# A change to a kernel

A Trainium2 kernel in Tile for eight cores. Each change is traced through the code before it is run; then its result is given, and at the end why.

## The inputs

From the reference program:

~~~python
D_MODEL = 1024
BATCH = 1
SEQ = 256
DEPTH = 1
HEAD_DIM = 64
N_FOX_HEADS = D_MODEL // 128
N_DIFF_HEADS = D_MODEL // 256
DIFF_V_DIM = 2 * HEAD_DIM
FOX_WIDTH = N_FOX_HEADS * HEAD_DIM
DIFF_QK_WIDTH = N_DIFF_HEADS * 2 * HEAD_DIM
DIFF_WIDTH = N_DIFF_HEADS * DIFF_V_DIM
MIX_WIDTH = FOX_WIDTH + DIFF_WIDTH
FOX_Q0 = 0
FOX_K0 = FOX_Q0 + FOX_WIDTH
FOX_V0 = FOX_K0 + FOX_WIDTH
FOX_F0 = FOX_V0 + FOX_WIDTH
DIFF_Q0 = FOX_F0 + N_FOX_HEADS
DIFF_K0 = DIFF_Q0 + DIFF_QK_WIDTH
DIFF_V0 = DIFF_K0 + DIFF_QK_WIDTH
IN_WIDTH = DIFF_V0 + DIFF_WIDTH
BLOCK_Q = 128
NUM_BUCKETS = 32
MAX_DISTANCE = 128
N_EXPERTS = 32
TOP_K = 4
D_FF = D_MODEL
SWIGLU_ALPHA = 1.702
SWIGLU_LIMIT = 7.0
MOE_BLOCK = 256
PLE_DIM = 256
NORM_EPS = 1e-6
NEG_INF = -1e30
kernel_name = 'hybrid_fox_diffattn_moe_ple'
_drawn_inputs = setup_float32
def setup_float32(seed: int = 0) -> dict:
    key = jax.random.key(0)
    ks = jax.random.split(key, 26)
    f32 = jnp.float32
    nrm = lambda k, shape, s: jax.random.normal(k, shape, f32) * s
    gain = lambda k, shape: 1.0 + 0.02 * jax.random.normal(k, shape, f32)
    return {
        'x': nrm(ks[0], (BATCH, SEQ, D_MODEL), 1.0),
        'p': nrm(ks[1], (DEPTH, BATCH, SEQ, PLE_DIM), 1.0),
        'rel_bias': nrm(ks[2], (NUM_BUCKETS, N_DIFF_HEADS), 0.3),
        'g_attn': gain(ks[3], (DEPTH, D_MODEL)),
        'w_in': nrm(ks[4], (DEPTH, D_MODEL, IN_WIDTH), D_MODEL ** -0.5),
        'b_f': 3.0 + 0.5 * jax.random.normal(ks[5], (DEPTH, N_FOX_HEADS), f32),
        'g_fox_q': gain(ks[6], (DEPTH, HEAD_DIM)),
        'g_fox_k': gain(ks[7], (DEPTH, HEAD_DIM)),
        'g_diff_q': gain(ks[8], (DEPTH, HEAD_DIM)),
        'g_diff_k': gain(ks[9], (DEPTH, HEAD_DIM)),
        'lambda_q1': nrm(ks[10], (DEPTH, HEAD_DIM), 0.1),
        'lambda_k1': nrm(ks[11], (DEPTH, HEAD_DIM), 0.1),
        'lambda_q2': nrm(ks[12], (DEPTH, HEAD_DIM), 0.1),
        'lambda_k2': nrm(ks[13], (DEPTH, HEAD_DIM), 0.1),
        'g_subln': gain(ks[14], (DEPTH, DIFF_V_DIM)),
        'w_out': nrm(ks[15], (DEPTH, MIX_WIDTH, D_MODEL), MIX_WIDTH ** -0.5),
        'g_mlp': gain(ks[16], (DEPTH, D_MODEL)),
        'w_router': nrm(ks[17], (DEPTH, D_MODEL, N_EXPERTS), D_MODEL ** -0.5),
        'b_router': nrm(ks[18], (DEPTH, N_EXPERTS), 0.01),
        'w1': nrm(ks[19], (DEPTH, N_EXPERTS, D_MODEL, 2 * D_FF), D_MODEL ** -0.5),
        'b1': nrm(ks[20], (DEPTH, N_EXPERTS, 2 * D_FF), 0.01),
        'w2': nrm(ks[21], (DEPTH, N_EXPERTS, D_FF, D_MODEL), D_FF ** -0.5),
        'b2': nrm(ks[22], (DEPTH, N_EXPERTS, D_MODEL), 0.01),
        'g_ple': gain(ks[23], (DEPTH, D_MODEL)),
        'w_ple_gate': nrm(ks[24], (DEPTH, D_MODEL, D_MODEL), D_MODEL ** -0.5),
        'w_ple_proj': nrm(ks[25], (DEPTH, PLE_DIM, D_MODEL), PLE_DIM ** -0.5),
    }
def setup_float32(seed=0):
    import zlib
    import numpy as np
    out = dict(_drawn_inputs(seed))
    spreads = {}
    factors = {'g_fox_q': 5.014,
     'g_fox_k': 5.149,
     'lambda_q1': 6.816,
     'g_subln': 2.746,
     'b1': 8.0,
     'b2': 8.0,
     'g_ple': 200.0,
     'b_router': 2.892}
    for name, (base, spread) in spreads.items():
        noise = np.random.default_rng([zlib.crc32(name.encode()), seed]).standard_normal(out[name].shape)
        drawn = base * np.exp(spread * noise) if base else spread * noise
        out[name] = __import__('jax').numpy.asarray(drawn.astype(out[name].dtype))
    for name, factor in factors.items():
        out[name] = (out[name] * factor).astype(out[name].dtype)
    return out
def setup_inputs():
    return {k: jnp.asarray(v).astype(jnp.bfloat16) for k, v in setup_float32(0).items()}
~~~

## The kernel

This version passes the check below. Parts that the changes do not touch are left out, as marked.

~~~python
import math
import ml_dtypes
import numpy as np
import concourse.bass as bass
from concourse import mybir
BF = mybir.dt.bfloat16
F32 = mybir.dt.float32
I32 = mybir.dt.int32
ACT = mybir.ActivationFunctionType
ALU = mybir.AluOpType
AX = mybir.AxisListType
EX = ("core_a", "core_b", "hbm")
# ... lines 13 to 15 left out
W_BUFS = 14
# ... lines 17 to 33 left out
def _consts():
    i = np.arange(128)
    ident = np.eye(128)
    anti = np.eye(128)[::-1]
    mask = np.where(i[None, :] <= i[:, None], 0.0, NEG)
    su = (i[:, None] < i[None, :]).astype(np.float64)
    ones = np.ones((128, 128))
    iota = np.tile(np.arange(256)[None, :], (128, 1)).astype(np.float64)
    si = np.zeros((128, 2, 32))
# ... lines 43 to 59 left out
def kernel(tc, ins, outs):
    nc = tc.nc
    V, A, T, G, SP = nc.vector, nc.scalar, nc.tensor, nc.gpsimd, nc.sync
    PSUM = bass.MemoryType.PSUM
    out = outs[0]
    x, p_in, w_in = ins["x"][0], ins["p"][0, 0], ins["w_in"][0]
    w_out, w_rt = ins["w_out"][0], ins["w_router"][0]
    w1, b1, w2, b2 = ins["w1"][0], ins["b1"][0], ins["w2"][0], ins["b2"][0]
# ... lines 68 to 71 left out
    sp_pid = SP.partition_id()
    g_pid = G.partition_id()
# ... lines 74 to 76 left out
    A.preload_act_table_set("natural_log_exp_and_others")
    import contextlib
    st = contextlib.ExitStack()
    with st:
        cst = st.enter_context(tc.sbuf_pool(name="cst", bufs=1))
        wst = st.enter_context(tc.sbuf_pool(name="wst", bufs=W_BUFS))
        dr = st.enter_context(tc.tile_pool(name="dr", bufs=1, space=bass.MemoryType.DRAM))
        st.enter_context(tc.manual_schedule())
# ... lines 85 to 91 stand in the diff
        onesf = cst.tile([128, 128], F32, name="onesf")
        VT = cst.tile([128, 32], F32, name="VT")
        b1g = cst.tile([128, 32], F32, name="b1g")
        b1l = cst.tile([128, 32], F32, name="b1l")
        b2s = cst.tile([4, 1024], BF, name="b2s")
        pp = cst.tile([128, 256], F32, name="pp")
        br_t = cst.tile([128, 32], BF, name="br_t")
        epst = cst.tile([128, 1], F32, name="epst")
        wpj = cst.tile([128, 2, 1024], BF, name="wpj")
        p_sb = cst.tile([32, 256], BF, name="p_sb")
        ident = ck[:, 0:128]
        anti = ck[:, 128:256]
        maskc = ck[:, 256:384]
        su = ck[:, 384:512]
        ones = ck[:, 512:640]
        iota = ck[:, 640:896]
        si = ck[:, 896:960].rearrange("p (a o) -> p a o", a=2)
        blk = ck[:, 960:1088]
        oh = ck[0:33, 1088:1472]
        def rsqrt(dst, src, tmp, scale):
            A.activation(tmp, src, ACT.Ln, bias=epst[:], scale=scale)
            A.activation(dst, tmp, ACT.Exp, scale=-0.5)
        with tc.sbuf_pool(name="at", bufs=1) as at:
            wi = at.tile([128, 8, 577], BF, name="wi")
# ... lines 116 to 119 left out
            VR = at.tile([32, 128], BF, name="VR")
            rel = at.tile([33, 1], BF, name="rel")
            bf_t = at.tile([128, 1], BF, name="bf_t")
# ... lines 123 to 127 left out
            UO = at.tile([128, 256], F32, name="UO")
            V.memset(zz[:], 0.0)
            V.memset(rel[32:33, :], 1.0)
            V.memset(VR[:], 1.25)
            V.memset(epst[:], EPS)
            V.memset(onesf[:], 1.0)
            V.memset(UO[:, 128:256], 1.0)
            bd = at.tile([128, 128], BF, name="bd")
            V.memset(bd[:], 0.0)
            for i in range(2):
                V.memset(bd[i * 64:(i + 1) * 64, i * 64:(i + 1) * 64], 1.0)
            for a in range(2):
                V.memset(pk[a][:, 97:98], 0.0)
# ... lines 141 to 146 stand in the diff
            G.dma_start(out=bf_t[:], in_=ins["b_f"][0, bass.ds(g_pid, 1)].partition_broadcast(128))
            for i, nm in enumerate(("lambda_q1", "lambda_k1", "lambda_q2", "lambda_k2")):
                G.dma_start(out=lams[:, i, :], in_=ins[nm][:, :])
            G.dma_start(out=VR[20:21, 64:128], in_=ins["g_subln"][:, bass.ds((g_pid % 2) * 64, 64)])
            G.dma_start(out=VR[21:22, :], in_=ins["g_mlp"][:, bass.ds(g_pid * 128, 128)])
            for a in range(2):
                SP.dma_start(out=x_sb[:, a, :], in_=x[a * 128:(a + 1) * 128, :])
# ... lines 154 to 158 left out
                (320, 64, sp_pid * 64 + 512),
                (384, 64, sp_pid * 64 + 1024),
                (448, 64, sp_pid * 64 + 2568),
                (512, 64, sp_d * 128 + 2632 - sp_h * 64),
# ... lines 163 to 176 stand in the diff
                s1 = w1[e].rearrange("(k p) n -> p k n", p=128)
                for j in range(4):
                    t = wst.tile([128, 2, 2048], BF, name="wt")
                    for i in range(2):
                        stream.append(SP.dma_start(out=t[:, i, :], in_=s1[:, 2 * j + i, :]))
                    w1t[e, j] = t
                s2 = w2[e].rearrange("(k p) n -> p k n", p=128)
                for j in range(2):
                    t = wst.tile([128, 4, 1024], BF, name="wt")
# ... lines 186 to 199 stand in the diff
            junk = at.tile([128, 1024], BF, name="junk")
            lnt = at.tile([128, 2], F32, name="lnt")
            rx = at.tile([128, 2], F32, name="rx")
            erow = at.tile([1, 256], BF, name="erow")
# ... lines 204 to 206 left out
            xh = at.tile([128, 8, 256], BF, name="xh")
            xl = at.tile([128, 8, 256], BF, name="xl")
# ... lines 209 to 213 left out
            bff = at.tile([128, 1], F32, name="bff")
            sq = [at.tile([128, 256], BF, name=f"sq{c}") for c in range(3)]
            rr = [at.tile([128, 256], F32, name=f"rr{c}") for c in range(3)]
            lf = at.tile([128, 2], F32, name="lf")
            fa = at.tile([128, 2], F32, name="fa")
            fqT = at.tile([65, 256], F32, name="fqT")
            fkT = at.tile([65, 256], F32, name="fkT")
            dqT = at.tile([128, 256], F32, name="dqT")
            dkT = at.tile([128, 256], F32, name="dkT")
            lamn = at.tile([128, 1], F32, name="lamn")
            gqf = at.tile([128, 1], F32, name="gqf")
            gqd = at.tile([128, 1], F32, name="gqd")
# ... lines 226 to 229 left out
            nm = [at.tile([128, 3], F32, name=f"nm{a}") for a in range(2)]
# ... lines 231 to 237 left out
            with tc.tile_pool(name="ps1", bufs=1, space=PSUM) as ps1, \
                    tc.collective(replica_groups=GROUPS, shared_outs=[MX[0][:], MX[1][:]], sems=2) as cc:
# ... lines 240 to 243 left out
                PT = [bank() for _ in range(3)]
# ... lines 245 to 259 left out
                for k in range(8):
                    if k % 2:
                        V.tensor_scalar(xh[:, k, :], xt[1][:, k // 2, :], ga[:, k:k + 1], None, op0=ALU.mult)
                    else:
                        A.activation(xh[:, k, :], xt[0][:, k // 2, :], ACT.Copy, scale=ga[:, k:k + 1])
                V.tensor_copy(rbrow[:], rbp)
                V.tensor_copy(xoc[:], x_sb[:, :, bass.ds(v_pid * 128, 128)])
                for k in range(8):
                    V.scalar_tensor_tensor(xl[:, k, :], xt[k % 2][:, k // 2, :], ga[:, k:k + 1], xh[:, k, :], op0=ALU.mult, op1=ALU.subtract)
                V.memset(fqT[64:65, :], 1.0)
                G.dma_start(out=rb_d[:], in_=rbrow[:])
                G.dma_start(out=H[:], in_=_hankel(rb_d[:]))
                G.dma_start(out=wr_b[:], in_=w_rt[:, :])
                G.dma_start(out=BR[:], in_=b1.rearrange("e (f n) -> (e f) n", n=256))
                G.dma_start(out=br_t[:], in_=ins["b_router"][0].partition_broadcast(128))
                G.dma_start(out=b2s[:], in_=b2[:, :])
                pv_ = p_in.rearrange("(a s t) d -> s a t d", a=2, s=8)
                for a in range(2):
                    G.dma_start(out=p_sb[a * 16:(a + 1) * 16, :], in_=pv_[bass.ds(g_pid, 1), a].rearrange("s t d -> (s t) d"))
# ... lines 279 to 289 stand in the diff
                def fproj(a):
                    for k in range(8):
                        T.matmul(tiny[:, 400 + a:401 + a], xh[:, k, a * 128:(a + 1) * 128], wi[:, k, 576:577], start=k == 0, stop=k == 7)
                def norm(c):
                    A.activation(sq[c][:], PT[c][:, 0:256], ACT.Square)
                    T.matmul(PT[c][:, 256:512], bd[:], sq[c][:], start=True, stop=False)
# ... lines 296 to 327 stand in the diff
                    sl = slice(a * 128, (a + 1) * 128)
                    for j in range(2):
                        js = slice(j * 64, (j + 1) * 64)
                        SS[a][j] = s = bank()[:, 0:ke]
                        T.matmul(s, dqT[js, sl], dkT[js, 0:ke], start=True, stop=False)
                        T.matmul(s, anti, H[:, 256 - ke:256], start=False, stop=True)
                def sfox(a):
                    ke = 128 * (a + 1)
                    sl = slice(a * 128, (a + 1) * 128)
                    SS[a][2] = s = bank()[:, 0:ke]
                    T.matmul(s, fqT[:, sl], fkT[:, 0:ke], start=True, stop=False)
                    T.matmul(s[:, sl], ident, maskc, start=False, stop=True)
                def soft(a, i):
                    V.tensor_reduce(nm[a][:, i:i + 1], SS[a][i], axis=AX.X, op=ALU.max, negate=True)
                    A.activation(E[a][:, i, :], SS[a][i], ACT.Exp, bias=nm[a][:, i:i + 1], accum_out=sm[a][:, i:i + 1])
                def comb(a):
                    V.reciprocal(rs[a][:, 0:2], sm[a][:, 0:2])
                    V.scalar_tensor_tensor(rs[a][:, 3:4], rs[a][:, 1:2], lamn[:], sm[a][:, 0:1], op0=ALU.mult, op1=ALU.mult)
                    V.scalar_tensor_tensor(E[a][:, 0, :], E[a][:, 1, :], rs[a][:, 3:4], E[a][:, 0, :], op0=ALU.mult, op1=ALU.add)
                def ptr(a, i):
                    t = bank()[:].bitcast(BF)[:, 0:128 * (a + 1)].rearrange("p (b t) -> p b t", b=a + 1)
                    for b in range(a + 1):
                        T.transpose(t[:, b, :], E[a][:, (2, 0)[i], b * 128:(b + 1) * 128], ident)
                    (V.tensor_copy if i else A.copy)(eT[a][i][:], t)
                op = [None, None]
                def pv(a, i):
                    if op[a] is None:
                        op[a] = bank()
                    cs = (slice(0, 64), slice(64, 192))[i]
                    for b in range(a + 1):
                        T.matmul(op[a][:, cs], eT[a][i][:, b, :], v_sb[b][:, cs], start=b == 0, stop=b == a)
                def subln(a):
                    A.activation(oj[:], op[a][:, 64:192], ACT.Square, scale=rs[a][:, 0:1], accum_out=so[a][:, 0:1])
                    rsqrt(so[a][:, 2:3], so[a][:, 0:1], so[a][:, 1:2], 1.0 / 128)
                    V.tensor_scalar(mix[a][:, 64:128], op[a][:, 64:128], rs[a][:, 0:1], so[a][:, 2:3], op0=ALU.mult, op1=ALU.mult)
                def send(a):
                    V.reciprocal(rs[a][:, 2:3], sm[a][:, 2:3])
                    V.tensor_scalar(mix[a][:, 0:64], op[a][:, 0:64], rs[a][:, 2:3], None, op0=ALU.mult)
                    mp = bank()[:, 0:128]
                    T.transpose(mp, mix[a][:], identf[:])
                    A.activation(mixT[a][:, 0, :], mp, ACT.Copy, scale=gm[:])
# ... lines 369 to 390 stand in the diff
                V.scalar_tensor_tensor(ls[:, 0:1], ls[:, 3:4], -0.2, ls[:, 2:3], op0=ALU.add, op1=ALU.subtract)
                T.matmul(tiny[:, 4:5], onesf[0:1, :], ls[:, 0:1], start=True, stop=True)
                soft(0, 2)
                V.tensor_copy(lamn[:], tiny[:, 4:5])
                comb(0)
                soft(1, 2)
                comb(1)
                for a in range(2):
                    A.activation(v_sb[a][:], pb[a][:, 0:192], ACT.Copy, scale=rx[:, a:a + 1])
                xop = tiny[:, 64:192].bitcast(BF)
                for a in range(2):
                    T.transpose(xop[:, a * 128:(a + 1) * 128], xoc[:, a, :], ident)
# ... lines 403 to 406 left out
                V.tensor_scalar(gm[:], VT[:, 20:21], 0.8, None, op0=ALU.mult)
# ... lines 408 to 421 left out
                cc.wait_inc(cc.sems[0], inc0, acquire=[MX[0][:]])
                cc.wait_inc(cc.sems[1], inc1, acquire=[MX[1][:]])
            with tc.tile_pool(name="ps3", bufs=1, space=PSUM) as ps3, \
                    tc.collective(replica_groups=GROUPS, shared_outs=[PK[0][:], PK[1][:]], sems=2) as cc:
                incs = []
                for a in range(2):
# ... lines 428 to 435 left out
                    hT = at.tile([128, 128], F32, name="hT", bufs=2)
                    V.scalar_tensor_tensor(hT[:], ht[:], VT[:, 21:22], xo[:, a * 128:(a + 1) * 128], op0=ALU.mult, op1=ALU.add)
                    ho = at.tile([128, 128], F32, name="ho", bufs=2)
                    hj = at.tile([128, 128], F32, name="hj", bufs=2)
                    V.tensor_tensor(ho[:], hp[:], xoc[:, a, :], op=ALU.add)
                    lp_ = ps3.tile([128, 32], F32, name="lp_", bufs=2)
                    T.matmul(lp_[:], hT[:], wr_f[:], start=True, stop=True)
                    A.activation(hj[:], ho[:], ACT.Square, accum_out=pk[a][:, 96:97])
                    A.activation(pk[a][:, 0:64].bitcast(BF), ho[:], ACT.Copy)
                    V.tensor_copy(pk[a][:, 64:96], lp_[:])
                    incs.append(cc.remote_dma_broadcast_einops(PK[a][:], pk[a][:], remote_sem=cc.sems[a], repeat="R p f -> S p R f"))
                for dst, o in ((b1g, 0), (b1l, 1)):
                    bps = ps3.tile([128, 32], BF, name="bps", bufs=1)
                    T.transpose(bps[:], BR[:, o::2], ident[0:32, 0:32])
                    V.tensor_scalar(dst[:], bps[:], float(o), None, op0=ALU.add)
                for a in range(2):
                    cc.wait_inc(cc.sems[a], incs[a], acquire=[PK[a][:]])
# ... lines 453 to 468 stand in the diff
                G.memset(t[:], 0.0)
        lg = mo.tile([128, 2, 33], F32, name="lg")
        rt = mo.tile([128, 2], F32, name="rt")
        rt1 = mo.tile([128, 2], F32, name="rt1")
        with tc.tile_pool(name="ps4", bufs=1, space=PSUM) as ps4:
            po = ps4.tile([128, 2, 4], F32, name="po")
            cnp = ps4.tile([1, 4], F32, name="cnp")
            l32, m8, nm1, lr, ex, gs = [[mo.tile([128, n], F32, name=f"{nm}{a}") for a in range(2)] for nm, n in
                                        (("l32", 32), ("m8", 8), ("nm1", 1), ("lr", 32), ("ex", 32), ("gs", 2))]
            pm = mo.tile([128, 2, 4], F32, name="pm")
            for a in range(2):
                V.tensor_reduce(lg[:, a, :], PK[a][:, :, 64:97].rearrange("p r e -> p e r"), axis=AX.X, op=ALU.add)
            rsqrt(rt[:], lg[:, :, 32:33].rearrange("p a o -> p (a o)"), rt1[:], 1.0 / 1024)
            for a in range(2):
                V.scalar_tensor_tensor(l32[a][:], lg[:, a, 0:32], rt[:, a:a + 1], br_t[:], op0=ALU.mult, op1=ALU.add)
# ... lines 484 to 491 left out
            for a in range(2):
                A.activation(xm[:, a], PK[a][:, :, 0:64].bitcast(BF), ACT.Copy, scale=rt[:, a:a + 1])
            T.matmul(cnp[:], ones[:, 0:1], mkl[:, 0, :], start=True, stop=False)
            T.matmul(cnp[:], ones[:, 0:1], mkl[:, 1, :], start=False, stop=True)
            T.matmul(po[:, 0, :], su, mkl[:, 0, :], start=True, stop=True)
            T.matmul(po[:, 1, :], ones, mkl[:, 0, :], start=True, stop=False)
# ... lines 498 to 507 stand in the diff
            for a in range(2):
                for e in range(4):
# ... lines 510 to 529 stand in the diff
            rA = regs(A, mybir.EngineType.Activation)
            for k in range(8):
                gp = ps4.tile([128, 4, 128], F32, name="gp", bufs=4)
                for a in range(2):
                    T.matmul(gp[:].shape_from_register(rT[7]), xm[:, a, k, :], Sel[:, a, :, 0:128].shape_from_register(rT[8]), start=a == 0, stop=a == 1)
                if k % 2:
                    V.tensor_scalar(xgT[:, k, :, 0:128].shape_from_register(rV[8]), gp[:].shape_from_register(rV[7]), VT[:, k:k + 1], None, op0=ALU.mult)
                else:
                    A.activation(xgT[:, k, :, 0:128].shape_from_register(rA[8]), gp[:].shape_from_register(rA[7]), ACT.Copy, scale=VT[:, k:k + 1])
            for k in range(8):
                gp = ps4.tile([128, 4, 128], F32, name="gp", bufs=4)
                for a in range(2):
                    T.matmul(gp[:].shape_from_register(rT[4]), xm[:, a, k, :], Sel[:, a, :, 128:256].shape_from_register(rT[5]), start=a == 0, stop=a == 1)
                if k % 2:
                    V.tensor_scalar(xgT[:, k, :, 128:256].shape_from_register(rV[5]), gp[:].shape_from_register(rV[4]), VT[:, k:k + 1], None, op0=ALU.mult)
                else:
                    A.activation(xgT[:, k, :, 128:256].shape_from_register(rA[5]), gp[:].shape_from_register(rA[4]), ACT.Copy, scale=VT[:, k:k + 1])
            for a in range(2):
                V.tensor_scalar(nm1[a][:], m8[a][:, 0:1], -1.0, None, op0=ALU.mult)
                V.tensor_scalar(mk[:, a, :], lr[a][:], -3.2e38, None, op0=ALU.is_lt)
                A.activation(ex[a][:], l32[a][:], ACT.Exp, bias=nm1[a][:])
            A.preload_act_table_set("sigmoid_and_others")
            for a in range(2):
                V.scalar_tensor_tensor(ex[a][:], ex[a][:], 1.0, mk[:, a, :], op0=ALU.mult, op1=ALU.mult, accum_out=gs[a][:, 0:1])
# ... lines 554 to 567 stand in the diff
                return ps5.tile([128, 512], F32, name="po2", bufs=2)
            def unit(e, f):
                pg = ps5.tile([128, 512], F32, name="pgl", bufs=2)[:].rearrange("p (o n) -> p o n", o=2)
                for o in range(2):
                    for k in range(8):
                        T.matmul(pg[:, o, :].shape_from_register(rT[e]), w1t[e, k // 2][:, k % 2, 256 * f + o:256 * f + 256:2],
# ... lines 574 to 633 stand in the diff
                    T.transpose(ptp[:, k, :], p_sb[:, k * 128:(k + 1) * 128], ident[0:32, 0:32])
                V.tensor_copy(pT[:], ptp)
                ppp = scratch()[:, 0:256]
                for g in range(4):
# ... lines 638 to 663 stand in the diff
            h2T = [ps6.tile([128, 4, 32], F32, name=f"h2T{c}") for c in range(2)]
            hnT = mo.tile([128, 8, 32], BF, name="hnT")
            zp = ps6.tile([128, 256], F32, name="zp")
            def tsum(c):
                for i in range(4):
                    j = 4 * c + i
# ... lines 670 to 683 stand in the diff
                        T.matmul(zp[g * 32:(g + 1) * 32, :], hnT[:, k, :], Wg[k // 4][:, k % 4, g * 256:(g + 1) * 256], start=k == 0, stop=k == 7, tile_position=(0, g * 32))
            for c in range(2):
                tsum(c)
                rsum(2 * c)
                rsum(2 * c + 1)
            sj = mo.tile([128, 256], F32, name="sj")
            s2 = mo.tile([128, 3], F32, name="s2")
            nh = mo.tile([128, 1], F32, name="nh")
            V.memset(nh[:], -0.5)
            A.activation(sj[:], h2p[:], ACT.Square, accum_out=s2[:, 0:1])
# ... lines 694 to 697 left out
            V.tensor_scalar(s2[:, 1:2], ssp[:], 1.0 / 1024, EPS, op0=ALU.mult, op1=ALU.add)
            G.tensor_tensor(s2[:, 2:3], s2[:, 1:2], nh[:], op=ALU.pow)
            zs = mo.tile([128, 256], F32, name="zs")
            A.activation(zs[:], zp[:], ACT.Sigmoid, scale=s2[:, 2:3])
            V.tensor_tensor(zs[:], zs[:], pp[:], op=ALU.mult)
            V.tensor_tensor(fin[:], h2p[:], zs[:], op=ALU.add)
            inc = cc.remote_dma_broadcast_einops(FIN, fin[:], remote_sem=cc.sems[0], repeat="R (g o) c -> S o R g c", sizes={"g": 4, "o": 32})
            cc.wait_inc(cc.sems[0], inc, acquire=[FIN])
        ov = out[0].rearrange("(a r t) d -> a t r d", a=2, r=8)
        SP.dma_start(out=ov[0], in_=FIN[0:16].rearrange("p r g c -> p r (g c)"))
        A.dma_start(out=ov[1], in_=FIN[16:32].rearrange("p r g c -> p r (g c)"))
def _hankel(src):
    return bass.AP(src.tensor, src.offset, [[1, 128], [1, 256]])
~~~

## The check

Each version is built for the chip and then run in the instruction-level simulator with its race detector on. The run must end, and the outputs must be finite and agree with the reference within bounds. A version can fail by a data race, a semaphore race, a deadlock, NaN or inf, wrong values, a read of memory that it has not written, or a refusal by the build. The simulator fills memory that was never written with NaN and refuses most reads of bytes that still belong to an earlier tile. Tile gives a tile its slot at its first write; tiles of one tag take their slots in the order in which the code first writes them, while other ready work may be reordered; a deadlock over slots is found when the kernel is built.

## Change 1, to the kernel above

~~~diff
--- before.py
+++ after.py
@@ -85,7 +85,7 @@
         ck = cst.tile([128, CW], BF, name="ck")
         x_sb = cst.tile([128, 2, 1024], BF, name="x_sb")
         PK = [cst.tile([128, 8, 98], F32, name=f"PK{a}") for a in range(2)]
-        RS = [cst.tile([128, 2, 512], BF, name=f"RS{c}") for c in range(2)]
+        RS = [cst.tile([128, 1024], BF, name=f"RS{a}") for a in range(2)]
         own = cst.tile([128, 2, 32], BF, name="own")
         identf = cst.tile([128, 128], F32, name="identf")
         blkf = cst.tile([128, 128], F32, name="blkf")
@@ -141,6 +141,11 @@
             A.dma_start(out=ck[:, 0:128], in_=pack_d[:, 0:128])
             A.dma_start(out=VA[:], in_=ins["g_attn"][0].rearrange("(k p) -> k p", p=128))
             A.dma_start(out=ck[:, 128:], in_=pack_d[:, 128:])
+            for r, nm in ((16, "g_diff_q"), (17, "g_diff_k"), (18, "g_fox_q"), (19, "g_fox_k")):
+                for h in range(2):
+                    A.dma_start(out=VR[r:r + 1, h * 64:(h + 1) * 64], in_=ins[nm][:, :])
+            A.dma_start(out=VR[0:8, :], in_=ins["g_mlp"][0].rearrange("(k p) -> k p", p=128))
+            A.dma_start(out=VR[8:16, :], in_=ins["g_ple"][0].rearrange("(k p) -> k p", p=128))
             wsrc = w_in.rearrange("(k p) n -> p k n", p=128)
             G.dma_start(out=rel[0:32, :], in_=ins["rel_bias"][:, bass.ds(g_d, 1)])
             G.dma_start(out=wi[:, :, 576:577], in_=wsrc[:, :, bass.ds(g_pid + 1536, 1)])
@@ -163,14 +168,8 @@
             ]
             for o, wd, off in cols:
                 SP.dma_start(out=wi[:, :, o:o + wd], in_=wsrc[:, :, bass.ds(off, wd)])
-            for r, nm in ((16, "g_diff_q"), (17, "g_diff_k"), (18, "g_fox_q"), (19, "g_fox_k")):
-                for h in range(2):
-                    SP.dma_start(out=VR[r:r + 1, h * 64:(h + 1) * 64], in_=ins[nm][:, :])
-            SP.dma_start(out=VR[0:8, :], in_=ins["g_mlp"][0].rearrange("(k p) -> k p", p=128))
-            SP.dma_start(out=VR[8:16, :], in_=ins["g_ple"][0].rearrange("(k p) -> k p", p=128))
             for hf in range(2):
                 SP.dma_start(out=wo[hf * 64:(hf + 1) * 64, :, :], in_=w_out[hf * 512:(hf + 1) * 512, :].rearrange("(r i) n -> i r n", i=64))
-            SP.dma_start(out=wpj[:], in_=ins["w_ple_proj"][0].rearrange("(k p) n -> p k n", p=128))
             stream = []
             w1t, w2t = {}, {}
             for e in range(4):
@@ -186,14 +185,15 @@
                     for i in range(0, 4, 2):
                         stream.append(SP.dma_start(out=t[:, i:i + 2, :], in_=s2[:, 4 * j + i:4 * j + i + 2, :]))
                     w2t[e, j] = t
+            stream.append(SP.dma_start(out=wpj[:], in_=ins["w_ple_proj"][0].rearrange("(k p) n -> p k n", p=128)))
             Wg = []
             for j in range(2):
                 t = wst.tile([128, 4, 1024], BF, name="wt")
                 for i in range(0, 4, 2):
                     stream.append(SP.dma_start(out=t[:, i:i + 2, :], in_=ins["w_ple_gate"][0].rearrange("(k p) n -> p k n", p=128)[:, 4 * j + i:4 * j + i + 2, :]))
                 Wg.append(t)
-            for i in range(2, len(stream)):
-                tc.add_manual_dep(stream[i].ins, stream[i - (2 if i < 2 * W_BUFS else 3)].ins.name,
+            for i in range(3, len(stream)):
+                tc.add_manual_dep(stream[i].ins, stream[i - 3].ins.name,
                                   mybir.DependencyInfo(mybir.DependencyClass.Sync, mybir.DependencyReason.DATA),
                                   reason="throttle")
             ss = at.tile([128, 2], F32, name="ss")
@@ -279,11 +279,9 @@
                 G.dma_start(out=own[:], in_=own_d[bass.ds(g_pid, 1), :, :].rearrange("o p f -> (o p) f").rearrange("p (a f) -> p a f", a=2))
                 for a in range(2):
                     A.activation(junk[:], x_sb[:, a, :], ACT.Square, accum_out=ss[:, a:a + 1])
-                def chunk(c):
-                    xs = (xh, xl)
-                    for i, xx in enumerate(xs):
-                        for k in range(8):
-                            T.matmul(PT[c][:, 0:256], wi[:, k, c * 128:(c + 1) * 128], xx[:, k, :], start=k == 0 and i == 0, stop=k == 7 and i == len(xs) - 1)
+                def chunk(c, i):
+                    for k in range(8):
+                        T.matmul(PT[c][:, 0:256], wi[:, k, c * 128:(c + 1) * 128], (xh, xl)[i][:, k, :], start=k == 0 and i == 0, stop=k == 7 and i == 1)
                 def vproj(a):
                     for k in range(8):
                         T.matmul(pb[a][:, 0:192], xh[:, k, a * 128:(a + 1) * 128], wi[:, k, 384:576], start=k == 0, stop=k == 7)
@@ -296,32 +294,35 @@
                     T.matmul(PT[c][:, 256:512], ones[0:1, :], erow[:], start=False, stop=True)
                     A.activation(rr[c][:], PT[c][:, 256:512], ACT.Ln, scale=1.0 / 64)
                     A.activation(rr[c][:], rr[c][:], ACT.Exp, scale=-0.5)
-                chunk(0)
+                chunk(0, 0)
+                chunk(0, 1)
                 for a in range(2):
                     T.transpose(tiny[0:1, 64 + a * 128:192 + a * 128], ss[:, a:a + 1], identf[:])
                 V.tensor_scalar(erow[:], tiny[0:1, 64:320], 64 * EPS / 1024, 64 * EPS * EPS, op0=ALU.mult, op1=ALU.add)
-                chunk(1)
-                norm(0)
-                for a in range(2):
-                    fproj(a)
+                rsqrt(rx[:], ss[:], lnt[:], 1.0 / 1024)
+                chunk(1, 0)
                 vps = tiny[:, 8:24].bitcast(BF)
                 T.transpose(vps, VR[:], ident[0:32, 0:32])
-                norm(1)
-                rsqrt(rx[:], ss[:], lnt[:], 1.0 / 1024)
-                V.tensor_copy(bff[:], bf_t[:])
                 V.tensor_copy(VT[:], vps)
                 V.scalar_tensor_tensor(gqd[:], VT[:, 16:17], 0.125, VT[:, 17:18], op0=ALU.mult, op1=ALU.mult)
                 V.scalar_tensor_tensor(gqf[:], VT[:, 18:19], 0.125, VT[:, 19:20], op0=ALU.mult, op1=ALU.mult)
-                V.scalar_tensor_tensor(dqT[:], PT[0][:, 0:256], gqd[:], rr[0][:], op0=ALU.mult, op1=ALU.mult)
-                V.tensor_tensor(dkT[:], PT[1][:, 0:256], rr[1][:], op=ALU.mult)
-                chunk(2)
+                chunk(1, 1)
+                norm(0)
+                for a in range(2):
+                    fproj(a)
+                V.tensor_copy(bff[:], bf_t[:])
                 for a in range(2):
                     V.tensor_scalar(fl[:, a:a + 1], tiny[:, 400 + a:401 + a], rx[:, a:a + 1], bff[:], op0=ALU.mult, op1=ALU.add)
                 V.scalar_tensor_tensor(fa[:], fl[:], -1.0, fl[:], op0=ALU.mult, op1=ALU.min)
+                V.scalar_tensor_tensor(dqT[:], PT[0][:, 0:256], gqd[:], rr[0][:], op0=ALU.mult, op1=ALU.mult)
+                chunk(2, 0)
+                norm(1)
                 A.activation(fa[:], fa[:], ACT.Exp)
                 A.activation(fa[:], fa[:], ACT.Ln, bias=1.0)
+                V.tensor_tensor(UO[:, 0:128], su, ident, op=ALU.add)
                 V.scalar_tensor_tensor(lf[:], fl[:], 0.0, fa[:], op0=ALU.min, op1=ALU.subtract)
-                V.tensor_tensor(UO[:, 0:128], su, ident, op=ALU.add)
+                V.tensor_tensor(dkT[:], PT[1][:, 0:256], rr[1][:], op=ALU.mult)
+                chunk(2, 1)
                 SS = [[None] * 3 for _ in range(2)]
                 def sdiff(a):
                     ke = 128 * (a + 1)
@@ -369,22 +370,22 @@
                     V.scalar_tensor_tensor(mixT[a][:, 1, :], mp, gm[:], mixT[a][:, 0, :], op0=ALU.mult, op1=ALU.subtract)
                     return cc.remote_dma_broadcast_einops(MX[a][:], mixT[a][:], remote_sem=cc.sems[a], repeat="R p a f -> S p R a f")
                 norm(2)
-                sdiff(0)
-                sdiff(1)
-                for a in range(2):
-                    vproj(a)
                 cps = bank()[0:1, 0:256]
                 T.matmul(cps, lf[:, 0:1], UO[:], start=True, stop=False)
                 T.matmul(cps[:, 128:256], lf[:, 1:2], UO[:, 0:128], start=False, stop=True)
+                V.tensor_scalar(fkT[64:65, :], cps, -1.0, None, op0=ALU.mult)
+                sdiff(0)
+                sdiff(1)
+                V.scalar_tensor_tensor(fqT[0:64, :], PT[2][0:64, 0:256], gqf[0:64, :], rr[2][0:64, :], op0=ALU.mult, op1=ALU.mult)
+                V.tensor_tensor(fkT[0:64, :], PT[2][64:128, 0:256], rr[2][64:128, :], op=ALU.mult)
                 soft(0, 0)
                 soft(0, 1)
-                V.tensor_scalar(fkT[64:65, :], cps, -1.0, None, op0=ALU.mult)
-                V.scalar_tensor_tensor(fqT[0:64, :], PT[2][0:64, 0:256], gqf[0:64, :], rr[2][0:64, :], op0=ALU.mult, op1=ALU.mult)
-                V.tensor_tensor(fkT[0:64, :], PT[2][64:128, 0:256], rr[2][64:128, :], op=ALU.mult)
+                soft(1, 0)
+                soft(1, 1)
                 sfox(0)
                 sfox(1)
-                soft(1, 0)
-                soft(1, 1)
+                for a in range(2):
+                    vproj(a)
                 V.tensor_tensor(lp[:], lams[:, 0::2, :], lams[:, 1::2, :], op=ALU.mult)
                 V.tensor_reduce(ls[:, 0:2], lp[:], axis=AX.X, op=ALU.add)
                 A.activation(ls[:, 2:4], ls[:, 0:2], ACT.Exp)
@@ -453,16 +454,16 @@
         mo = st.enter_context(tc.sbuf_pool(name="mo", bufs=1))
         xm = mo.tile([128, 2, 8, 128], BF, name="xm")
         Sel = mo.tile([128, 2, 4, 256], BF, name="Sel")
-        GST = mo.tile([128, 4, 2, 256], BF, name="GST")
+        GST = mo.tile([128, 4, 3, 256], BF, name="GST")
         xgT = mo.tile([128, 8, 4, 256], BF, name="xgT")
         FIN = xgT[0:32]
         mk = mo.tile([128, 2, 32], BF, name="mk")
         mkl = mo.tile([128, 2, 4], BF, name="mkl")
         gl = mo.tile([128, 2, 4], F32, name="gl")
         glb = mo.tile([128, 2, 4], BF, name="glb")
-        gsl = mo.tile([128, 4, 2], F32, name="gsl")
-        cn = mo.tile([1, 2], F32, name="cn")
-        ci = mo.tile([1, 7], I32, name="ci")
+        gsl = mo.tile([128, 4, 3], F32, name="gsl")
+        cn = mo.tile([1, 3], F32, name="cn")
+        ci = mo.tile([1, 8], I32, name="ci")
         swi = [[mo.tile([128, 4, 256], BF, name=f"{n}_{b}") for n in "gls"] for b in range(2)]
         for b in range(2):
             for t in swi[b]:
@@ -498,10 +499,11 @@
             T.matmul(po[:, 1, :], su, mkl[:, 1, :], start=False, stop=True)
             V.tensor_reduce(cn[:, 0:1], cnp[:], axis=AX.X, op=ALU.max)
             V.tensor_scalar(ci[:, 0:4], cnp[:], 1.0, None, op0=ALU.max)
-            V.tensor_scalar(cn[:, 1:2], cn[:, 0:1], -128.0, 512.0, op0=ALU.add, op1=ALU.mult)
+            V.tensor_scalar(cn[:, 1:2], cn[:, 0:1], -192.0, 512.0, op0=ALU.add, op1=ALU.mult)
+            V.tensor_scalar(cn[:, 2:3], cn[:, 0:1], -64.0, 512.0, op0=ALU.add, op1=ALU.mult)
             V.tensor_scalar(ci[:, 4:5], cn[:, 0:1], 1.0, 128.0, op0=ALU.max, op1=ALU.min)
             V.tensor_scalar(ci[:, 5:6], cn[:, 0:1], -128.0, 1.0, op0=ALU.add, op1=ALU.max)
-            V.tensor_scalar(ci[:, 6:7], cn[:, 1:2], 1.0, 512.0, op0=ALU.max, op1=ALU.min)
+            V.tensor_scalar(ci[:, 6:8], cn[:, 1:3], 1.0, 512.0, op0=ALU.max, op1=ALU.min)
             for a in range(2):
                 V.scalar_tensor_tensor(pm[:, a, :], mkl[:, a, :], -1000.0, po[:, a, :], op0=ALU.mult, op1=ALU.add)
             V.tensor_scalar(pm[:], pm[:], 1000.0, None, op0=ALU.add)
@@ -510,20 +512,20 @@
                     V.tensor_scalar(Sel[:, a, e, :], iota, pm[:, a, e:e + 1], None, op0=ALU.is_equal)
             def regs(eng, et):
                 _, vs = nc.values_load_multi_w_load_instructions(
-                    ci[0:1, 0:7], engines=[et], min_val=1, max_val=512,
+                    ci[0:1, 0:8], engines=[et], min_val=1, max_val=512,
                     skip_runtime_bounds_check_because="clamped above: counts lie in 1..256 and widths in 1..512")
                 pats = [[(1, vs[e])] for e in range(4)]
                 pats += [[(1, vs[5]), (128, 4)], [(1, vs[5]), (256, 4)], [(1, vs[6])]]
-                pats += [[(1, vs[4]), (128, 4)], [(1, vs[4]), (256, 4)]]
+                pats += [[(1, vs[4]), (128, 4)], [(1, vs[4]), (256, 4)], [(1, vs[7])]]
                 if eng is not T:
                     pats += [[(1, vs[e]), (256, 4)] for e in range(4)]
                 rr = [eng.shape_register(i) for i in range(len(pats))]
-                order = [7, 8, 4, 5, 0, 1, 2, 3, 6] + list(range(9, len(pats)))
+                order = [7, 8, 4, 5, 0, 1, 2, 3, 6, 9] + list(range(10, len(pats)))
                 for i in range(0, len(order), 4):
                     eng.move_shape([rr[n] for n in order[i:i + 4]], [pats[n] for n in order[i:i + 4]])
                 return rr
             wu2 = ps4.tile([128, 512], F32, name="wu2")
-            for _ in range(7):
+            for _ in range(5):
                 T.matmul(wu2[:], ident, xm[:, 0, 0:4, :], start=True, stop=True)
             rT = regs(T, mybir.EngineType.PE)
             rV = regs(V, mybir.EngineType.DVE)
@@ -554,14 +556,12 @@
                 V.reciprocal(gs[a][:, 1:2], gs[a][:, 0:1])
                 V.tensor_scalar(gl[:, a, :], ex[a][:, bass.ds(v_pid * 4, 4)], gs[a][:, 1:2], None, op0=ALU.mult)
             V.tensor_copy(glb[:], gl[:])
-        ysend = [mo.tile([128, 2, 512], BF, name=f"ysend{c}") for c in range(2)]
         fin = mo.tile([128, 256], BF, name="fin")
         hb = [mo.tile([128, 8, 256], BF, name=f"hb{i}") for i in range(2)]
-        oes = [mo.tile([128, 2, 1024], BF, name=f"oe{i}") for i in range(2)]
+        oes = [mo.tile([128, 5, 512], BF, name=f"oe{i}") for i in range(2)]
         glT = mo.tile([4, 2, 128], BF, name="glT")
+        ysend = [oes[0][:, 2 * a:2 * a + 2, :].rearrange("p c n -> p (c n)") for a in range(2)]
         pT = mo.tile([128, 2, 32], BF, name="pT")
-        for i in range(2):
-            G.memset(oes[i][:, 1, :], 0.0)
         with tc.tile_pool(name="ps5", bufs=1, space=PSUM) as ps5,                 tc.collective(replica_groups=GROUPS, shared_outs=[RS[0][:], RS[1][:]], sems=2) as cc:
             y = [[ps5.tile([128, 512], F32, name=f"y{a}{c}") for c in range(2)] for a in range(2)]
             def scratch():
@@ -574,60 +574,69 @@
                                  xgT[:, k, e, :].shape_from_register(rT[e]), start=k == 0, stop=k == 7)
                 g_, l_, s_ = swi[f // 4]
                 i, c = f % 4, e * 8 + f
+                A.activation(l_[:, i, :].shape_from_register(rA[e]), pg[:, 1, :].shape_from_register(rA[e]), ACT.Identity, bias=b1l[:, c:c + 1])
                 V.tensor_scalar(g_[:, i, :].shape_from_register(rV[e]), pg[:, 0, :].shape_from_register(rV[e]), b1g[:, c:c + 1], 7.0, op0=ALU.add, op1=ALU.min)
                 if i == 3:
-                    A.activation(s_[:].shape_from_register(rA[9 + e]), g_[:].shape_from_register(rA[9 + e]), ACT.Sigmoid, scale=1.702)
-                V.tensor_scalar(l_[:, i, :].shape_from_register(rV[e]), pg[:, 1, :].shape_from_register(rV[e]), b1l[:, c:c + 1], 8.0, op0=ALU.add, op1=ALU.min)
+                    A.activation(s_[:].shape_from_register(rA[10 + e]), g_[:].shape_from_register(rA[10 + e]), ACT.Sigmoid, scale=1.702)
                 if i == 3:
                     hs = slice(f - 3, f + 1)
-                    lo, hi = slice(0, 128), slice(128, 256)
-                    V.tensor_scalar(l_[:].shape_from_register(rV[9 + e]), l_[:].shape_from_register(rV[9 + e]), -6.0, None, op0=ALU.max)
-                    for w in (lo, hi):
-                        V.tensor_tensor(l_[:, :, w], l_[:, :, w], g_[:, :, w], op=ALU.mult)
-                    for w in (lo, hi):
-                        V.tensor_tensor(hb[e % 2][:, hs, w], l_[:, :, w], s_[:, :, w], op=ALU.mult)
+                    V.tensor_scalar(l_[:].shape_from_register(rV[10 + e]), l_[:].shape_from_register(rV[10 + e]), 8.0, -6.0, op0=ALU.min, op1=ALU.max)
+                    V.tensor_tensor(l_[:], l_[:], g_[:], op=ALU.mult)
+                    V.tensor_tensor(hb[e % 2][:, hs, :], l_[:], s_[:], op=ALU.mult)
             def second(e):
                 oe, hbT = oes[e % 2], hb[e % 2]
-                ps = [scratch() for _ in range(2)]
-                for j in range(2):
+                po_ = scratch()
+                for f in range(8):
                     for c in range(2):
-                        for f in range(4 * j, 4 * j + 4):
-                            T.matmul(ps[c][:], hbT[:, f, 0:128], w2t[e, j][:, f % 4, c * 512:(c + 1) * 512], start=f == 0, stop=f == 7)
-                A.activation(oe[:, 0, 0:512], ps[0][:], ACT.Copy, scale=gsl[:, e, 0:1])
-                V.tensor_scalar(oe[:, 0, 512:1024], ps[1][:], gsl[:, e, 0:1], None, op0=ALU.mult)
+                        T.matmul(po_[c * 64:(c + 1) * 64, :], hbT[:, f, 0:64], w2t[e, f // 4][:, f % 4, c * 512:(c + 1) * 512],
+                                 start=f == 0, stop=f == 7, tile_position=(0, c * 64))
+                A.activation(oe[:, 0, 0:256], po_[:, 0:256], ACT.Copy, scale=gsl[:, e, 0:1])
+                V.tensor_scalar(oe[:, 0, 256:512], po_[:, 256:512], gsl[:, e, 0:1], None, op0=ALU.mult)
+                n = 0
+                for w, r, o in ((1, 9, 64), (2, 6, 128)):
+                    for c in range(2):
+                        pc_ = scratch() if n % 2 else ps5.tile([128, 512], F32, name="pgl", bufs=2)
+                        n += 1
+                        for f in range(8):
+                            T.matmul(pc_[:].shape_from_register(rT[r]), hbT[:, f, o:o + 128],
+                                     w2t[e, f // 4][:, f % 4, c * 512:(c + 1) * 512].shape_from_register(rT[r]), start=f == 0, stop=f == 7)
+                        A.activation(oe[:, 2 * w - 1 + c, :].shape_from_register(rA[r]), pc_[:].shape_from_register(rA[r]), ACT.Copy, scale=gsl[:, e, w:w + 1])
+                for a in range(2):
+                    ta = slice(a * 128, (a + 1) * 128)
+                    for c in range(2):
+                        h = slice(c * 64, (c + 1) * 64)
+                        T.matmul(y[a][c][:], GST[h, e, 0, ta], oe[h, 0, :], start=e == 0, stop=False)
+                    for w, r in ((1, 9), (2, 6)):
+                        for c in range(2):
+                            T.matmul(y[a][c][:].shape_from_register(rT[r]), GST[:, e, w, ta], oe[:, 2 * w - 1 + c, :].shape_from_register(rT[r]),
+                                     start=False, stop=e == 3 and w == 2)
+            def setup(e):
+                t = scratch()
+                gt = t[:].bitcast(BF)[:, 0:768].rearrange("p (w t) -> p w t", w=3)
+                gq = t[:, 400:403]
+                for a in range(2):
+                    ta = slice(a * 128, (a + 1) * 128)
+                    for c in range(2):
+                        T.transpose(gt[c * 64:(c + 1) * 64, 0, ta], Sel[:, a, e, 0:64], ident, **({"tile_position": (0, 64)} if c else {}))
+                    for w, o in ((1, 64), (2, 128)):
+                        T.transpose(gt[:, w, ta], Sel[:, a, e, o:o + 128], ident)
                 for c in range(2):
-                    p2 = ps5.tile([128, 512], F32, name="pgl", bufs=2)
-                    for f in range(8):
-                        T.matmul(p2[:].shape_from_register(rT[6]), hbT[:, f, 128:256],
-                                 w2t[e, f // 4][:, f % 4, c * 512:(c + 1) * 512].shape_from_register(rT[6]), start=f == 0, stop=f == 7)
-                    A.activation(oe[:, 1, c * 512:(c + 1) * 512].shape_from_register(rA[6]), p2[:].shape_from_register(rA[6]), ACT.Copy, scale=gsl[:, e, 1:2])
-                for c in range(2):
-                    cs = slice(c * 512, (c + 1) * 512)
                     for a in range(2):
-                        T.matmul(y[a][c][:], GST[:, e, 0, a * 128:(a + 1) * 128], oe[:, 0, cs], start=False, stop=False)
+                        T.matmul(gq[c * 64:(c + 1) * 64, 0:1], Sel[:, a, e, 0:64], glb[:, a, e:e + 1], start=a == 0, stop=a == 1, tile_position=(0, c * 64))
+                for w, o in ((1, 64), (2, 128)):
                     for a in range(2):
-                        T.matmul(y[a][c][:].shape_from_register(rT[6]), GST[:, e, 1, a * 128:(a + 1) * 128], oe[:, 1, cs].shape_from_register(rT[6]),
-                                 start=False, stop=e == 3)
-            def setup():
-                for e in range(4):
-                    gt = scratch()[:].bitcast(BF)[:, 0:512].rearrange("p (w t) -> p w t", w=2)
-                    for w in range(2):
-                        for a in range(2):
-                            T.transpose(gt[:, w, a * 128:(a + 1) * 128], Sel[:, a, e, w * 128:(w + 1) * 128], ident)
-                    (A.copy if e % 2 else V.tensor_copy)(GST[:, e], gt)
-                gq = scratch()
-                for e in range(4):
-                    for w in range(2):
-                        for a in range(2):
-                            T.matmul(gq[:, e * 2 + w:e * 2 + w + 1], Sel[:, a, e, w * 128:(w + 1) * 128], glb[:, a, e:e + 1], start=a == 0, stop=a == 1)
-                V.tensor_copy(gsl[:].rearrange("p e w -> p (e w)"), gq[:, 0:8])
+                        T.matmul(gq[:, w:w + 1], Sel[:, a, e, o:o + 128], glb[:, a, e:e + 1], start=a == 0, stop=a == 1)
+                A.copy(GST[:, e], gt)
+                V.tensor_copy(gsl[:, e, 0:2], gq[:, 0:2])
+                V.tensor_copy(gsl[64:128, e, 2:3], gq[64:128, 2:3])
+            def bias2():
                 glp = scratch()[0:4, 0:256].rearrange("p (a t) -> p a t", a=2)
                 for a in range(2):
                     T.transpose(glp[:, a, :], gl[:, a, :], identf[:])
                 V.tensor_copy(glT[:], glp)
                 for a in range(2):
                     for c in range(2):
-                        T.matmul(y[a][c][:], glT[:, a, :], b2s[:, c * 512:(c + 1) * 512], start=True, stop=False)
+                        T.matmul(y[a][c][:], glT[:, a, :], b2s[:, c * 512:(c + 1) * 512], start=False, stop=False)
             def ple():
                 ptp = scratch()[:].bitcast(BF)[:, 0:64].rearrange("p (k t) -> p k t", k=2)
                 for k in range(2):
@@ -638,26 +647,22 @@
                     for k in range(2):
                         T.matmul(ppp[g * 32:(g + 1) * 32, :], pT[:, k, :], wpj[:, k, g * 256:(g + 1) * 256], start=k == 0, stop=k == 1, tile_position=(0, g * 32))
                 V.tensor_copy(pp[:], ppp)
-            for f in range(8):
-                unit(0, f)
-            setup()
             for e in range(4):
-                if e == 1:
-                    unit(e + 1, 0)
-                    unit(e + 1, 1)
+                for f in range(8):
+                    unit(e, f)
+                    if f == 5:
+                        setup(e)
+                if e == 3:
+                    bias2()
                 second(e)
-                if e == 2:
-                    ple()
-                if e < 3:
-                    for f in range(2 if e == 1 else 0, 8):
-                        unit(e + 1, f)
             incs = []
-            for c in range(2):
-                V.tensor_copy(ysend[c][:, 0, :], y[0][c][:])
-                A.copy(ysend[c][:, 1, :], y[1][c][:])
-                incs.append(cc.remote_dma_broadcast_einops(RS[c][:], ysend[c][:], remote_sem=cc.sems[c], rearrange="R (S t) a d -> S (R t) a d"))
-            for c in range(2):
-                cc.wait_inc(cc.sems[c], incs[c], acquire=[RS[c][:]])
+            for a in range(2):
+                V.tensor_copy(ysend[a][:, 0:512], y[a][0][:])
+                A.copy(ysend[a][:, 512:1024], y[a][1][:])
+                incs.append(cc.remote_dma_broadcast_einops(RS[a][:], ysend[a], remote_sem=cc.sems[a], rearrange="R (S t) d -> S (R t) d"))
+            ple()
+            for a in range(2):
+                cc.wait_inc(cc.sems[a], incs[a], acquire=[RS[a][:]])
         with tc.tile_pool(name="ps6", bufs=1, space=PSUM) as ps6, \
                 tc.collective(replica_groups=GROUPS, shared_outs=[FIN], sems=1) as cc:
             h2p = ps6.tile([128, 256], F32, name="h2p")
@@ -670,14 +675,14 @@
                     for a in range(2):
                         T.matmul(h2T[c][:, i, :], PK[a][:, j, 0:64].bitcast(BF), own[:, a, :], start=a == 0, stop=False)
                     for a in range(2):
-                        T.matmul(h2T[c][:, i, :], RS[c][:, a, i * 128:(i + 1) * 128], si[:, a, :], start=False, stop=a == 1)
+                        T.matmul(h2T[c][:, i, :], RS[a][:, j * 128:(j + 1) * 128], si[:, a, :], start=False, stop=a == 1)
                 V.tensor_tensor(hnT[:, 4 * c:4 * c + 4, :], h2T[c][:], VT[:, 8 + 4 * c:12 + 4 * c].unsqueeze(2).to_broadcast([128, 4, 32]), op=ALU.mult)
             def rsum(g):
                 gs_ = slice(g * 32, (g + 1) * 32)
                 for a in range(2):
                     T.matmul(h2p[gs_, :], own[:, a, :], PK[a][:, 2 * g:2 * g + 2, 0:64].bitcast(BF), start=a == 0, stop=False, tile_position=(0, g * 32))
                 for a in range(2):
-                    T.matmul(h2p[gs_, :], si[:, a, :], RS[g // 2][:, a, (g % 2) * 256:(g % 2) * 256 + 256], start=False, stop=a == 1, tile_position=(0, g * 32))
+                    T.matmul(h2p[gs_, :], si[:, a, :], RS[a][:, g * 256:(g + 1) * 256], start=False, stop=a == 1, tile_position=(0, g * 32))
             def gate(c):
                 for k in range(4 * c, 4 * c + 4):
                     for g in range(4):
~~~

### Trace

1. Hunks, in order.
 - RS: two `[128, 1024]` BF tiles, 2 KiB each as before, now indexed by token half.
 - VR loads: moved from the SP queue to the ACT queue.
 - wpj: its load joins `stream` before Wg. Throttle distance becomes 3.
 - Attention: `chunk(c, i)` split in two; norm, VT, lf, cps, sfox and vproj reordered (PT banks, tiny, `bank()` slots).
 - mo tiles: GST gets 3 windows, gsl `[128, 4, 3]`, cn 3 wide, ci 8 wide.
 - Registers: a new width from `cn - 64`, the old one from `cn - 192`; new pats index 9. Warm-up drops from 7 to 5.
 - oes: five rows of 512. ysend aliases oes[0]. The memsets of oes go.
 - unit/second/setup: windows of slots 0..63 (twice, on two partition halves), 64..191 and 128..255. Bias moves to bias2.
 - Tail: ple after the sends; tsum and rsum index RS[a].

2. VR on ACT. `V.memset(VR[:], 1.25)` precedes the row loads in program order, and Tile orders the overlapping writes. Rows 0..19 come from ACT, and rows 20 and 21 still from G. All are traced before `T.transpose(vps, VR[:], ...)`. Closed.

3. Can the stream deadlock? Each expert has 6 `wt` tiles, so there are 24, plus 2 for Wg, over 14 slots. Tile 15 is w1t[2,2]. It takes the slot of w1t[0,0], which unit(0,·) frees without needing anything later on SP. Wg takes slots of tiles 11 and 12 (w2t[1]), freed by second(1). wpj waits behind w2t[3], and its only reader, ple, comes after second(3). Stream entry i waits on i-3, which is earlier on the same queue. No cycle.

4. PT banks. chunk(1,0) leaves its group open while vps is written to tiny, another bank. chunk(1,1) uses `start=k == 0 and i == 0`, which is False, so it adds. norm(0) starts columns 256:512 of PT[0] after chunk(0,1) has stopped, so clearing those bits loses nothing. norm(1) runs inside the open chunk 2, but on PT[1]. erow is written before norm(0). rx is written before the fl lines. VT precedes gqd and gqf, which precede dqT and fqT. Closed.

5. Does the new `bank()` order wait on itself? First writes run cps, four SS tiles from sdiff, two from sfox. On V, the cps copy, fqT, fkT and the four soft reductions all precede any need for sfox. So PT[2], cps and the sdiff banks can be released without a later PE instruction. The bank count is left out, but no backward dependency appears. lf is written before cps, and `fkT[64:65, :]` before sfox.

6. Registers. T has 4 + 3 + 3 = 10 pats, and `order` names 0..9. V and A have 14, and `range(10, 14)` covers the rest, matching `rA[10 + e]` and `rV[10 + e]`. `ci[:, 6:8]` is filled from `cn[:, 1:3]`, both columns written just above. The clamp to 1..512 means that even an unused window runs with width 1.

7. SBUF growth in mo: GST +2048 B, oes +2048 B, ysend -4096 B, and gsl, cn and ci a few bytes. Growth is near zero.

8. PSUM in ps5: y 4 banks, po2 2, pgl 2, so 8. second allocates po_ (po2), then pgl, po2, pgl, po2, each evacuated before its tag comes round again. `po_` interleaves two groups over f, on partitions 0..63 and 64..127. The Trainium skill's PSUM page makes the cleared region bank × quadrants, so the second start does not clear the first. Legal.

9. y groups. At e = 0, `T.matmul(y[a][c][:], GST[h, e, 0, ta], oe[h, 0, :], start=e == 0, ...)` is the first write of each of the four banks, at full width 512. Later ones accumulate. bias2 now has start=False at e = 3, after the starts. The two K = 64 row tiles go to different banks, y[a][0] and y[a][1]. Closed.

10. setup's bank. gt takes 768 BF = 1536 bytes = fp32 columns 0..383, and gq takes 400..402, the same bank without overlap. All transposes precede the gq matmuls. Each gq pair (a = 0 start, a = 1 add) is issued back to back, so no start lands between them. Window 0 reaches rows 64..127 through tile_position (0, 64). GST[:, e] is fully written by `A.copy(GST[:, e], gt)`.

11. Are oe's missing memsets needed? With cn small, row `2*w-1+c` gets r columns, at least 1, on all 128 partitions. The y matmul reads the same row under the same register r (9 or 6). No unwritten column is read. hb is written in full by the unshaped products, whose sources were memset. Closed.

12. Who writes the scales? Reads: `scale=gsl[:, e, 0:1]`, then `scale=gsl[:, e, w:w + 1]` for w = 1 and 2, all 128 partitions. Writes: `V.tensor_copy(gsl[:, e, 0:2], gq[:, 0:2])` fills columns 0 and 1 on 128 partitions. `V.tensor_copy(gsl[64:128, e, 2:3], gq[64:128, 2:3])` fills column 2 on partitions 64..127 only. Window 2 spans slots 128..255, and its lower half, slots 128..191, is also in window 1, so the code evidently needs zero scales there. A writer of `gsl[0:64, e, 2]` would have to exist.

13. Search for that writer. The memset in the mo section runs over `for t in swi[b]`, which does not include gsl. No added line clears gsl. The removed `V.tensor_copy(gsl[:].rearrange("p e w -> p (e w)"), gq[:, 0:8])` had filled the entire old tile, so the passing version needed no memset. Lines 484 to 491 are left out and unchanged; nothing printed suggests a clear there.

14. Consequence at e = 0, in second(0), w = 2. r = 6, and the width is at least 1 even when cn ≤ 192. The activation into `oe[:, 3, :]` therefore reads `gsl[0:64, 0, 2:3]` on every run. mo is opened after at closes, so the bytes either belong to an at tile or were never written. The first case is refused, and the second is a read of memory that it has not written.

15. Remaining places. ysend[0] covers oes[0] rows 0 and 1, and ysend[1] rows 2 and 3. The last oes[0] readers are the e = 2 matmuls, earlier in program order, so Tile orders the overwrite. RS[a] is 128 (R t) rows by 1024, consistent with `RS[a][:, j * 128:(j + 1) * 128]` for j up to 7 and with `g * 256` for g up to 3. ple's scratch is free by then.

16. Forecast. One fault stands: partitions 0..63 of gsl column 2 are read without a writer. It is met at the first second(0), for any routing and any schedule. The likely report is a read of unwritten or foreign memory. The residual chance of a pass rests on the left-out lines.

Verdict before the run: it reads memory that it has not written, or goes out of bounds (chance of passing: 6 in 100).

### Result

The version read memory that it had not written, or went out of bounds.

~~~text
concourse.bass_interp.WorkerFailure: Worker process crashed during simulation: 1 (exit code 1), 2 (exit code 1), 3 (exit code 1), 4 (exit code 1), 5 (exit code 1), 6 (exit code 1), 7 (exit code 1), 8 (exit code 1)
Worker 1 raised RuntimeError: Attempt to read data for sbuf tensor gsl_741 (id: 135) accessed memory that's potentially conflicting with
- xh_282 (line 207, id: 76)
(The other workers' errors are in this exception's `raised`, and on stderr.)
~~~

## Trying a fix

Step 12 found this fault. Worker 1's `gsl_741` (id 135) is its `gsl`, and `xh_282` (id 76) is the `at` tile that held those bytes, the first form named in step 14. Partitions 0..63 of column 2 need a zero for every expert; one memset supplies it.

~~~diff
--- before.py
+++ after.py
@@ -465,4 +465,5 @@
         cn = mo.tile([1, 3], F32, name="cn")
         ci = mo.tile([1, 8], I32, name="ci")
+        V.memset(gsl[0:64, :, 2:3], 0.0)
         swi = [[mo.tile([128, 4, 256], BF, name=f"{n}_{b}") for n in "gls"] for b in range(2)]
         for b in range(2):
~~~

The memset gives `gsl[0:64, e, 2]` a zero for all four experts, so slots 128..191 count once, through window 1. The two copies in `setup` fill the rest. It takes no new space. A second fault may still hide in the shared gt/gq bank, the aliased `ysend` or the tail, which the failing run did not reach; on reading they hold. Chance of passing: 83 in 100.

The patched version passed the check.

The run confirms that zeroing column 2 on partitions 0..63 cures the fault and that no second one stops the check; the patched version was not run on a chip. Nothing of the change is given up. The memset could as well stand on the Pool queue beside `G.memset(t[:], 0.0)`. The forecast wrongly lists the gt/gq bank as not reached: under `if f == 5:`, `setup(0)` comes before `second(0)`.

## Why change 1 failed

The deciding rule is the checker's: most reads of bytes that still belong to an earlier tile are refused, and that of a `scale=` operand is among them. Before the change, the removed copy of `gq[:, 0:8]` wrote the whole `[128, 4, 2]` tile, so no memset was needed.

A chip would be harmed too (not run). Old bf16 bytes of `xh`, read as fp32 scales, would add the expert outputs of any tokens in slots 128 to 191 a second time with a wrong weight, in only one column of each 512-column half while no count exceeds 192.

The trace in hindsight. The forecast was right. Steps 12 to 14 decided it; the message names an earlier owner from the `at` pool.

Steps 5 and 13 rested partly on left-out lines; the result settles step 13. For step 5, the failing version reached the simulator, so its build had found no deadlock over slots, and the patched version ran to the end with the same order.

To carry over. When a full-tile write is replaced by writes to parts of a tile, check that every partition and column a later operand reads, `scale=` operands included, still has a writer, above all where zero is the value the arithmetic relies on.
